# A change to a kernel

A Trainium2 kernel in raw Bass. Each change is traced through the code before it is run; then its result is given, and at the end why.

## The inputs

From the reference program:

~~~python
D_MODEL = 1024
BATCH = 1
SEQ = 1024
DEPTH = 1
GRID_W = 64
CTX_LEN = 256
D_RWKV = 512
D_CONV = 512
RWKV_HEAD = 64
RWKV_HEADS = D_RWKV // RWKV_HEAD
CONV_WIDTH = 3
LORA_W = 64
LORA_A = 64
LORA_G = 128
N_EXPERTS = 16
EC_CAPACITY = 2
D_EXPERT = 1024
NORM_EPS = 1e-6
GN_EPS = 64e-5
RWKV_COLS = 3 * D_RWKV + LORA_W + LORA_A + LORA_G
CONV_COLS = 3 * D_CONV
D_IN = RWKV_COLS + CONV_COLS
HEAD_DIM = 64
A_HEADS = D_MODEL // (2 * HEAD_DIM)
A_KV_HEADS = max(1, A_HEADS // 4)
A_WINDOW = 128
B_HEADS = D_MODEL // (2 * HEAD_DIM)
B_PATTERNS = ((128, 1), (512, 4), (2048, 16))
BLOCK = 128
ROPE_THETA = 10000.0
EPS = 1e-6
NEG = -1e30
A_WIDTH = A_HEADS * HEAD_DIM
A_KV_WIDTH = A_KV_HEADS * HEAD_DIM
B_WIDTH = B_HEADS * HEAD_DIM
MIX_WIDTH = A_WIDTH + B_WIDTH
IN_SPLITS = (A_WIDTH, A_KV_WIDTH, A_KV_WIDTH, A_WIDTH, B_WIDTH, B_WIDTH, B_WIDTH, B_WIDTH)
IN_WIDTH = sum(IN_SPLITS)
_drawn_inputs = setup_inputs
def setup_inputs(seed=0):
    out = dict(first_inputs(seed))
    for name, value in second_inputs(seed + 1).items():
        if name != "x":
            out[name + "_2"] = value
    return out
def setup_inputs(seed=0):
    import zlib
    import numpy as np
    out = dict(_drawn_inputs(seed))
    spreads = {}
    factors = {'c_ctx': 3.86,
     'norm1_g': 5.147,
     'norm2_g': 8.0,
     'w_lora_up': 22.987,
     'a0': 2.817,
     'k_k': 24.163,
     'k_a': 5.674,
     'gn_g': 64.0,
     'gn_b': 64.0,
     'final_g': 2.77,
     'norm_gain_2': 3.054,
     'q_norm_a_2': 8.0,
     'k_norm_a_2': 8.0,
     'sinks_a_2': 200.0,
     'q_norm_b_2': 8.0,
     'k_norm_b_2': 8.0}
    for name, (base, spread) in spreads.items():
        noise = np.random.default_rng([zlib.crc32(name.encode()), seed]).standard_normal(out[name].shape)
        drawn = base * np.exp(spread * noise) if base else spread * noise
        out[name] = __import__('jax').numpy.asarray(drawn.astype(out[name].dtype))
    for name, factor in factors.items():
        out[name] = (out[name] * factor).astype(out[name].dtype)
    return out
~~~

## The kernel

This version passes the check below. Parts that the changes do not touch are left out, as marked.

~~~python
from contextlib import ExitStack
import numpy as np
import concourse.bass as bass
from concourse import mybir
F32 = mybir.dt.float32
F32R = mybir.dt.float32r
U32 = mybir.dt.uint32
ALU = mybir.AluOpType
ACT = mybir.ActivationFunctionType
AX = mybir.AxisListType.X
P = 128
D = 1024
KT = D // P
T = 1024
TT = T // P
TC = 256
TA = TC + T
# ... lines 18 to 20 left out
NCH = TA // C
NCC = TC // C
HD = 64
HP = 4
# ... lines 25 to 30 stand in the diff
NEG = -1e30
LEVELS = (1, 2, 4, 8, 16, 32)
CONST_AT = {}
def _constants():
    p = np.arange(P)[:, None]
    j = np.arange(P)[None, :]
    t = np.arange(C)[None, :]
# ... lines 38 to 43 stand in the diff
        "one": np.ones((P, 1)),
# ... lines 45 to 55 left out
    at, cols = 0, []
# ... lines 57 to 89 left out
class Chain:
    def __init__(self, eng, sem):
        self.eng, self.sem, self.n = eng, sem, 0
    def __call__(self, ins):
        self.n += 1
        ins.then_inc(self.sem, 1)
        self.eng.wait_ge(self.sem, self.n)
class Shared:
    pass
def sb(nc, ctx, name, shape, dt=F32):
    return ctx.enter_context(nc.sbuf_tensor(name, shape, dt))
# ... lines 101 to 110 left out
def sems(nc, signals, *names):
    return [signals.new(n) for n in names]
def ring_sems(nc, signals, name, n):
    return [signals.new(f"{name}{i}") for i in range(n)]
def phase_project(nc, g, ctx0):
    NB = 4
    MODS = [2, 5]
    NX = TA // P
    XR, WR, SR, RR, MR = 5, 2, 3, 4, 2
# ... lines 120 to 138 left out
        hTh = sb(nc, ctx, "hT_hi", [P, KT, TA], F32R)
        hTl = sb(nc, ctx, "hT_lo", [P, KT, TA], F32R)
        sq = rest[:, 0, :]
        part = rest[:, 1, :].rearrange("p (r n) -> p r n", r=2)
        three = sb(nc, ctx, "x_rows", [P, 3, D])
        xin = [three[:, 0], three[:, 1], three[:, 2], rest[:, 2], rest[:, 3]]
        ss = sb(nc, ctx, "x_ss", [P, NX])
        rs = sb(nc, ctx, "x_rs", [P, NX])
        w = sb(nc, ctx, "w_in_ring", [P, WR, KT, P])
        wh = sb(nc, ctx, "w_in_hi", [P, SR, KT, P], F32R)
        wl = sb(nc, ctx, "w_in_lo", [P, SR, KT, P], F32R)
# ... lines 150 to 156 left out
        sig = sb(nc, ctx, "sig_c", [P, 16])
# ... lines 158 to 164 left out
        x_in = ring_sems(nc, ctx0, "pj_x_in", XR)
# ... lines 166 to 173 left out
        block = ctx.enter_context(nc.Block())
        ctx_v = g.i["ctx"].rearrange("a (t p) d -> (a t) p d", p=P)
        x_v = g.i["x"].rearrange("a (t p) d -> (a t) p d", p=P)
# ... lines 177 to 501 left out
def phase_wkv(nc, g, ctx0):
# ... lines 503 to 506 left out
    W = HP * C
# ... lines 508 to 525 left out
    HALVES = (slice(0, C), slice(C, P))
# ... lines 527 to 568 left out
        up_in, zeroed, tanh_ok, halved, fade_done, chain_v, chain_a, chain_p = sems(
            nc, ctx0, "wk_up_in", "wk_zeroed", "wk_lora_tanh", "wk_halved", "wk_faded", "wk_chain", "wk_chain_a", "wk_chain_p")
        block = ctx.enter_context(nc.Block())
# ... lines 572 to 1042 left out
def phase_heads_out(nc, g, ctx0, blocks):
# ... lines 1044 to 1046 left out
    NBANK, RING = 6, 3
    NB = len(blocks)
    ROWS_OF = {4: 0, 5: 1, 10: 0, 11: 1}
# ... lines 1050 to 1059 left out
        sq = gt
# ... lines 1061 to 1067 left out
        part = sb(nc, ctx, "ada_part", [P, 2, 512])
        w_in = ring_sems(nc, ctx0, "ada_in_second", RING)
        multiplied, taken_part, summed, taken, row_in = sems(
            nc, ctx0, "ada_multiplied", "ada_part_taken2", "ada_summed2", "ada_taken_second", "ada_row_in")
        adaw = g.i["ada_w"].rearrange("l (k p) n -> p (l k) n", p=P)
        loaded, chain_v = sems(nc, ctx0, "ho_loaded", "ho_chain")
        rk_in = ring_sems(nc, ctx0, "ho_rkv_in", 2)
        done = {k: ctx0.new(f"ho_{k}") for k in ("mean", "var", "a", "gate", "wide", "bonus")}
        free = ring_sems(nc, ctx0, "ho_bank_free", NBANK)
        lora_ok, xg_ok, picked, a_read, kk_ok, squared, inverted, raised, rks_ok, shifted = sems(
            nc, ctx0, "ho_lora", "ho_xg", "ho_picked", "ho_a_read", "ho_two_less", "ho_squared", "ho_inverted",
            "ho_raised", "ho_rks", "ho_shifted")
        block = ctx.enter_context(nc.Block())
# ... lines 1081 to 1210 left out
            def gate(i):
                act.wait_ge(done["gate"], i + 1)
                act.activation(tok(gt, i), g.ps[bank("gate", i)][:, :], ACT.Copy).then_inc(free[bank("gate", i)], 1)
# ... lines 1214 to 1314 left out
def phase_mix_out(nc, g, ctx0):
    with ExitStack() as ctx:
        wraw, g1, w_in = g.wraw, g.g1, g.w_out_in
        wh = sb(nc, ctx, "w_out_hi", [P, KT, D], F32R)
        wl = sb(nc, ctx, "w_out_lo", [P, KT, D], F32R)
# ... lines 1320 to 1322 left out
        x1 = sb(nc, ctx, "x1", [P, 2, D])
        sq = sb(nc, ctx, "x1_sq", [P, D])
        ss = sb(nc, ctx, "x1_ss", [P, TT])
        rs = sb(nc, ctx, "x1_rs", [P, TT])
        xn = sb(nc, ctx, "x1n", [P, 2, D])
        h2 = sb(nc, ctx, "h2T", [P, 2, KT, P])
        rw = sb(nc, ctx, "router", [P, KT, NE])
        aff = sb(nc, ctx, "aff", [P, TT, NE])
        mx = sb(nc, ctx, "aff_max", [P, TT])
        w_hi, w_lo, m_hi, m_lo, rw_in, chain_v, chain_a = sems(
            nc, ctx0, "mo_w_hi", "mo_w_lo", "mo_mix_hi", "mo_mix_lo", "mo_router_in", "mo_chain", "mo_chain_a")
        x_in = ring_sems(nc, ctx0, "mo_x_in", 2)
        st1 = ring_sems(nc, ctx0, "mo_x1_out", 2)
        stn = ring_sems(nc, ctx0, "mo_xn_out", 2)
        prod, x1_ok, sumsq, xn_ok, turned, h2_ok, logit, ex_ok, shifted, aff_ok, aff_t = sems(
            nc, ctx0, "mo_prod", "mo_x1", "mo_sumsq", "mo_xn", "mo_turned", "mo_h2", "mo_logits", "mo_exp", "mo_shifted",
# ... lines 1339 to 1345 stand in the diff
            sp.dma_start(x1_v[t], x1[:, t % 2, :]).then_inc(st1[t % 2], 16)
            sp.wait_ge(xn_ok, t + 1)
            sp.dma_start(xn_v[t], xn[:, t % 2, :]).then_inc(stn[t % 2], 16)
# ... lines 1349 to 1365 left out
        def _(pool):
            for t in range(TT):
                pool.wait_ge(m_hi, t + 1)
                if t >= 2:
                    pool.wait_ge(prod, t - 1)
                pool.tensor_tensor(ml[:, t % 2, 0:4, :], g.yT[:, :, t * P:(t + 1) * P], mh[:, t % 2, 0:4, :], ALU.subtract)
                pool.tensor_tensor(ml[:, t % 2, 4:8, :], g.bT[:, :, t * P:(t + 1) * P], mh[:, t % 2, 4:8, :], ALU.subtract).then_inc(m_lo, 1)
        @block.tensor
        def _(pe):
# ... lines 1375 to 1406 left out
            route(TT - 2)
# ... lines 1408 to 1414 stand in the diff
            def split_mix(t):
                if t >= 2:
                    act.wait_ge(prod, t - 1)
# ... lines 1418 to 1442 left out
        def _(dve):
# ... lines 1444 to 1470 left out
            dve.tensor_tensor(aff[:, :, :], lg, wide(mx[:, :]), ALU.subtract).then_inc(shifted, 1)
            dve.wait_ge(ex_ok, 1)
            step(dve.tensor_reduce(mx[:, :], aff[:, :, :], AX, ALU.add))
# ... lines 1474 to 1481 stand in the diff
    PART = KT // PARTS
# ... lines 1483 to 1489 left out
    with ExitStack() as ctx:
        w = sb(nc, ctx, "exp_w", [P, RING, PART, D])
        wl = sb(nc, ctx, "exp_w_lo", [P, RH, PART, D], F32R)
        wh = sb(nc, ctx, "exp_w_hi", [P, RH, PART, D], F32R)
# ... lines 1494 to 1498 left out
        hid = sb(nc, ctx, "hid", [P, D])
# ... lines 1500 to 1516 stand in the diff
        src = {"gate": g.i["exp_w_gate"], "up": g.i["exp_w_up"], "down": g.i["exp_w_down"]}
# ... lines 1518 to 1523 left out
        def _(sp):
            for n, (kind, e, h) in enumerate(loads):
                if n >= RING:
                    sp.wait_ge(lo_ok, n - RING + 1)
                sp.dma_start(w[:, n % RING, :, :], src[kind][0, e].rearrange("(k p) n -> p k n", p=P)[:, h * PART:(h + 1) * PART, :]).then_inc(w_in[n % RING], 16)
        @block.gpsimd
        def _(pool):
            def gather(e):
# ... lines 1532 to 1546 stand in the diff
            for e in range(NE):
                if e + 2 < NE:
                    gather(e + 2)
                pool.wait_ge(o_ok, e + 1)
                if e >= 1:
                    pool.wait_ge(added, 16 * e)
                pool.indirect_dma_start(g.moe, bass.IndirectOffsetOnAxis(ap=g.idxT[:, e:e + 1], axis=0), o[:, e % 2, :], None,
                                        compute_op=ALU.add).then_inc(added, 16)
            pool.wait_ge(added, 16 * NE)
        @block.tensor
        def _(pe):
# ... lines 1558 to 1573 left out
            def product(kind, e, bank, lhs_hi, lhs_lo):
                for h in range(PARTS):
                    n = place[kind, e, h]
                    pe.wait_ge(lo_ok, n + 1)
                    for k in range(PART):
                        kk = h * PART + k
                        for p, (lhs, wide) in enumerate(((lhs_lo, wh[:, n % RH]), (lhs_hi, wl[:, n % RH]), (lhs_hi, wh[:, n % RH]))):
                            for q in range(2):
                                mm = pe.matmul(g.ps[bank + q][:, :], lhs[:, kk, :], wide[:, k, q * 512:(q + 1) * 512],
# ... lines 1583 to 1590 stand in the diff
                    pe.wait_ge(xs_ok, e + 1)
                    if e >= 1:
                        pe.wait_ge(hid_ok, e)
# ... lines 1594 to 1607 left out
            def split(n):
                act.wait_ge(w_in[n % RING], 16 * (n // RING + 1))
                if n >= RH:
                    act.wait_ge(w_read, n - RH + 1)
                for k in range(PART):
                    last = act.activation(wh[:, n % RH, k, :], w[:, n % RING, k, :], ACT.Copy)
                last.then_inc(hi_ok, 1)
# ... lines 1615 to 1644 left out
        def _(dve):
            step = Chain(dve, chain_v)
            def split(n):
                dve.wait_ge(hi_ok, n + 1)
                if n >= RH:
                    dve.wait_ge(w_read, n - RH + 1)
                dve.tensor_tensor(wl[:, n % RH, :, :], w[:, n % RING, :, :], wh[:, n % RH, :, :], ALU.subtract).then_inc(lo_ok, 1)
# ... lines 1652 to 1660 left out
            for r in range(CAP // 8):
                v = vals[:, 8 * r:8 * r + 8]
                step(dve.max(v, g.affT[:, :]))
                step(dve.max_index(idx[:, 8 * r:8 * r + 8], v, g.affT[:, :]))
# ... lines 1665 to 1675 stand in the diff
                    for q in range(2):
                        s = slice(q * 512, (q + 1) * 512)
                        dve.wait_ge(sig, 2 * e + q + 1)
# ... lines 1679 to 1690 left out
                if kind == "down":
                    dve.wait_ge(w_read, n)
                    if e >= 2:
# ... lines 1694 to 1840 stand in the diff
def phase_second_project(nc, g, ctx0):
    NB = len(BLOCKS)
# ... lines 1843 to 1849 stand in the diff
        wh = sb(nc, ctx, "w2_hi", [P, SR, 512], F32R)
        wl = sb(nc, ctx, "w2_lo", [P, SR, 512], F32R)
        hss = sb(nc, ctx, "h_ss", [P, 8])
        hrs = sb(nc, ctx, "h_rs", [P, 8])
# ... lines 1854 to 1871 stand in the diff
        gates = [(n, t) for n, t in tiles if BLOCKS[n][2] in ("ga", "gb")]
# ... lines 1873 to 1876 left out
        def wait_slot(eng, q):
            if q >= SR:
                blk, k = pieces[q - SR]
                if k < KT - 1:
                    eng.wait_ge(released, (KT - 1) * blk + k + 1)
                else:
# ... lines 1883 to 1889 stand in the diff
                sp.dma_start(w[:, q % WR, 0:width(q)], g.i["w_in_2"][0, k * P:(k + 1) * P, at:at + width(q)]).then_inc(w_in[q % WR], 16)
                if q == WR - 1:
                    sp.dma_start(rope[:, :, :, :], g.i["rope"].rearrange("p (t q c) -> p t q c", t=TT, q=4)).then_inc(tab_in, 16)
                    for i, name in enumerate(("q_norm_a_2", "k_norm_a_2", "q_norm_b_2", "k_norm_b_2")):
                        sp.dma_start(gains[:, i, :], g.i[name].to_broadcast([P, HD])).then_inc(gain_in, 16)
# ... lines 1895 to 1912 stand in the diff
                    load_h(HT + 2)
                    load_h(HT + 3)
        @block.tensor
        def _(pe):
            def turn(i):
# ... lines 1918 to 1921 left out
                bank = g.ps[4 + i % 2]
# ... lines 1923 to 1932 stand in the diff
                    q = KT * blk + k
                    if t % HT == 0:
                        pe.wait_ge(w_lo, q + 1)
                    for p, (lhs, rhs) in enumerate(((hTl, wh), (hTh, wl), (hTh, wh))):
                        mm = pe.matmul(g.ps[m % 4][:, 0:cols], lhs[:, t % HT, k, :], rhs[:, q % SR, 0:cols],
                                       start=(k == 0 and p == 0), stop=(k == KT - 1 and p == 2))
                    if t % HT == HT - 1 and k < KT - 1:
                        mm.then_inc(released, 1)
# ... lines 1941 to 1946 stand in the diff
                act.wait_ge(w_in[q % WR], 16 * (q // WR + 1))
                wait_slot(act, q)
                act.activation(wh[:, q % SR, 0:width(q)], w[:, q % WR, 0:width(q)], ACT.Copy).then_inc(w_hi, 1)
            def store_gate(i):
                n, t = gates[i]
# ... lines 1952 to 1959 stand in the diff
                act.wait_ge(prod, m + 1)
# ... lines 1961 to 1968 left out
                elif kind in ("ga", "gb"):
                    i = gate_no[n, t]
                    if i >= 2:
                        act.wait_ge(g.gates_out[i % 2], 16 * (i // 2))
# ... lines 1973 to 1978 stand in the diff
# ... lines 1979 to 1981 left out
# ... lines 1982 to 1990 stand in the diff
            dve.wait_ge(tab_in, 16)
            stored = set()
            def store(i):
                if i in stored:
                    return
                stored.add(i)
                n, t = rots[i]
                kind = BLOCKS[n][2]
                dve.wait_ge(rturned, i + 1)
                k = 2 if kind == "kva" else 4
                dst = {"qa": g.qaT, "kva": g.kaT, "qb": g.qbT, "kb": g.kbT}[kind]
# ... lines 2002 to 2007 stand in the diff
                    wide = nh * HD
                    dve.wait_ge(squared, i + 1)
                    dve.tensor_reduce(hss[:, 0:nh], sq[:, 0:wide].rearrange("p (h d) -> p h d", d=HD), AX, ALU.add).then_inc(hsum, 1)
# ... lines 2011 to 2045 left out
                elif kind == "vb":
                    if t % HT == 0:
                        store(rot_no[tiles[m - 1]])
                    dve.wait_ge(prod, m + 1)
                    dve.tensor_copy(g.vb[:, t, :], bank[:, :]).then_inc(taken, 1)
                else:
# ... lines 2052 to 2057 stand in the diff
    with ExitStack() as ctx:
        bias = sb(nc, ctx, "bias_sb", [P, T + 2 * P])
# ... lines 2060 to 2067 left out
        (loaded, sunk, qk, part, maxed, exped, pturned, pcopied_v, pcopied_a, pv, chain_v, out_ok) = sems(
            nc, ctx0, "at_loaded", "at_sunk", "at_scores", "at_part", "at_max", "at_exp", "at_turned", "at_copied_v", "at_copied_a",
            "at_pv", "at_chain", "at_out")
        block = ctx.enter_context(nc.Block())
# ... lines 2072 to 2082 left out
        def split(i):
            n = keys(i)[1]
            return n if not pairs[i // 2][0] else min(4, n) if n > 4 else 0
        @block.sync
        def _(sp):
            sp.dma_start(bias[:, :], g.i["bias"]).then_inc(loaded, 16)
            sp.dma_start(sinks[:, :], g.i["sinks_a_2"].to_broadcast([P, AH])).then_inc(loaded, 16)
# ... lines 2090 to 2222 left out
        wh = sb(nc, ctx, "w_out2_hi", [P, KT, D], F32R)
        wl = sb(nc, ctx, "w_out2_lo", [P, KT, D], F32R)
# ... lines 2225 to 2229 left out
        x_in = ring_sems(nc, ctx0, "so_x_in", 2)
        g_in = ring_sems(nc, ctx0, "so_gates_in", 2)
        w_in = ring_sems(nc, ctx0, "so_w_in", 3)
        gated, w_hi, w_lo, turned, m_hi, m_lo, prod, ok = sems(
            nc, ctx0, "so_gated", "so_w_hi", "so_w_lo", "so_turned", "so_mix_hi", "so_mix_lo", "so_prod", "so_ok")
        block = ctx.enter_context(nc.Block())
# ... lines 2236 to 2248 left out
            def store(t):
                sp.wait_ge(ok, t + 1)
                sp.dma_start(out_v[t], xin[:, t % 2, :]).then_inc(g.out_done[t % 2], 16)
# ... lines 2252 to 2287 left out
        def _(act):
            def split(t):
                act.wait_ge(turned, t + 1)
                if t >= 2:
                    act.wait_ge(prod, t - 1)
                for q in range(2):
                    last = act.activation(mh[:, t % 2, 4 * q:4 * q + 4, :].rearrange("p k t -> p (k t)"), g.ps[4 + q][:, :], ACT.Copy)
                last.then_inc(m_hi, 1)
            split(0)
            for k in range(KT):
                act.wait_ge(w_in[k % 3], 16 * (k // 3 + 1))
                act.activation(wh[:, k, :], wraw[:, k % 3, :], ACT.Copy).then_inc(w_hi, 1)
            for t in range(1, TT):
                split(t)
        @block.vector
        def _(dve):
            def gate(t):
                dve.wait_ge(g_in[t % 2], 16 * (t // 2 + 1))
                if t >= 2:
                    dve.wait_ge(turned, t - 1)
                dve.tensor_tensor(mix[:, t % 2, 0:512], g.oa[:, t, :], gt[:, t % 2, 0:512], ALU.mult)
                dve.tensor_tensor(mix[:, t % 2, 512:D], g.ob[:, t, :], gt[:, t % 2, 512:D], ALU.mult).then_inc(gated, 1)
# ... lines 2310 to 2332 left out
def phase_second(nc, g, signals):
    with ExitStack() as ctx:
        g.oa = sb(nc, ctx, "heads_a", [P, TT, AH * HD])
        g.ob = sb(nc, ctx, "heads_b", [P, TT, BH * HD])
        with ExitStack() as heads:
            g.qaT = sb(nc, heads, "qaT", [P, 4, T])
            g.kaT = sb(nc, heads, "kaT", [P, AKV, T])
# ... lines 2340 to 2345 stand in the diff
        phase_second_out(nc, g, signals)
def build(nc, args, out):
    g = Shared()
    g.i = args
    g.out = out
# ... lines 2351 to 2360 stand in the diff
        a = args[name]
# ... lines 2362 to 2367 left out
    with ExitStack() as ctx:
        g.ps = [ctx.enter_context(nc.psum_tensor(f"bank{b}", [P, 512], F32)) for b in range(8)]
        g.const = sb(nc, ctx, "const", [P, NCONST])
        g.pcol = sb(nc, ctx, "pcol", [P, NROWS])
        g.pcol2 = sb(nc, ctx, "pcol2", [P, 48])
# ... lines 2373 to 2375 left out
        g.valsT = sb(nc, ctx, "valsT", [P, NE])
        g.idxT = sb(nc, ctx, "idxT", [P, NE], U32)
        g.omu = sb(nc, ctx, "omu", [P, NRW])
        g.mus = sb(nc, ctx, "mus", [P, NRW, 6])
        def c(name):
            at, n = CONST_AT[name]
            return g.const[:, at:at + n]
# ... lines 2383 to 2385 left out
        def unit(n):
# ... lines 2387 to 2400 stand in the diff
                g.xg = sb(nc, mid, "xg", [P, T])
                phase_project(nc, g, signals)
# ... lines 2403 to 2407 left out
                g.w_out_in = ring_sems(nc, signals, "mo_w_in", 3)
                phase_heads_out(nc, g, signals, range(4, 12))
# ... lines 2410 to 2416 stand in the diff
        'a_lora_up', 'k_k', 'k_a', 'r_k', 'g_lora_up', 'gn_g', 'gn_b', 'conv_w', 'w_out', 'router_w', 'exp_w_gate',
        'exp_w_up', 'exp_w_down', 'final_g', 'norm_gain_2', 'w_in_2', 'q_norm_a_2', 'k_norm_a_2', 'sinks_a_2',
# ... lines 2419 to 2435 left out
~~~

## The check

Each version is built for the chip and then run in the instruction-level simulator with its race detector on. The run must end, and the outputs must be finite and agree with the reference within bounds. A version can fail by a data race, a semaphore race, a deadlock, NaN or inf, wrong values, a read of memory that it has not written, or a refusal by the build. The simulator fills memory that was never written with NaN and refuses most reads of bytes that still belong to an earlier tile.

## Change 1, to the kernel above

~~~diff
--- before.py
+++ after.py
@@ -25,6 +25,7 @@
 NRW = 14
 NE = 16
 CAP = 128
+SECOND = 32
 KAPPA = float(np.exp(-0.5))
 EPS = 1e-6
 GN_EPS = 64e-5
@@ -38,6 +39,7 @@
     q = p % C
     parts = {
         "ident": (p == j),
+        "flip": (p + j == P - 1),
         "head": (p // C == j // C),
         "chunk": np.broadcast_to((np.arange(8 * C) % C != 0)[None, :], (P, 8 * C)),
         "eye": (q == t),
@@ -1339,7 +1341,7 @@
             "mo_aff", "mo_aff_turned")
         block = ctx.enter_context(nc.Block())
         x_v = g.i["x"].rearrange("a (t p) d -> (a t) p d", p=P)
-        x1_v = g.x1_rows.rearrange("(t p) d -> t p d", p=P)
+        x1_v = g.moe.rearrange("(t p) d -> t p d", p=P)
         xn_v = g.xn_rows.rearrange("(t p) d -> t p d", p=P)
         def store(sp, t):
             sp.wait_ge(x1_ok, t + 1)
@@ -1408,7 +1410,9 @@
             route(TT - 1)
             pe.wait_ge(aff_ok, 1)
             for t in range(TT):
-                mm = pe.transpose(g.ps[t // 4][0:NE, (t % 4) * P:(t % 4 + 1) * P], aff[:, t, :], g.c("ident"))
+                lo, rows = (t, NE) if t < TT // 2 else (t - 2, SECOND + NE)
+                mm = pe.transpose(g.ps[t // 4][0:rows, (t % 4) * P:(t % 4 + 1) * P],
+                                  aff[:, lo:t + 1, :].rearrange("p t e -> p (t e)"), g.c("ident"))
             mm.then_inc(aff_t, 1)
         @block.scalar
         def _(act):
@@ -1474,8 +1478,9 @@
             step(dve.reciprocal(mx[:, :], mx[:, :]))
             dve.tensor_tensor(aff[:, :, :], aff[:, :, :], wide(mx[:, :]), ALU.mult).then_inc(aff_ok, 1)
             dve.wait_ge(aff_t, 1)
-            dve.tensor_copy(g.affT[:, 0:512], g.ps[0][0:NE, :])
-            dve.tensor_copy(g.affT[:, 512:T], g.ps[1][0:NE, :])
+            dve.tensor_copy(g.affT[0:SECOND, :], g.ps[1][0:SECOND, :])
+            step(dve.tensor_copy(g.affT[SECOND:SECOND + NE, :], g.ps[1][SECOND:SECOND + NE, :]))
+            dve.tensor_copy(g.affT[0:NE, :], g.ps[0][0:NE, :])
 def phase_experts(nc, g, ctx0):
     RING, RH = 6, 6
     PARTS = 4
@@ -1500,17 +1505,18 @@
         hidh = sb(nc, ctx, "hidT_hi", [P, KT, P], F32R)
         hidl = sb(nc, ctx, "hidT_lo", [P, KT, P], F32R)
         o = sb(nc, ctx, "exp_out", [P, 2, D])
-        vals = sb(nc, ctx, "vals", [NE, CAP])
-        idx = sb(nc, ctx, "idx", [NE, CAP], U32)
-        idxf = sb(nc, ctx, "idxf", [NE, CAP])
-        zero = hid
+        vals = sb(nc, ctx, "vals", [SECOND + NE, CAP])
+        idx = sb(nc, ctx, "idx", [SECOND + NE, CAP], U32)
+        idxf = sb(nc, ctx, "idxf", [SECOND + NE, CAP])
+        halves = sb(nc, ctx, "top_halves", [P, 2, 2, NE])
+        taken = sb(nc, ctx, "top_taken", [P, NE])
+        offset = sb(nc, ctx, "top_offset", [P, NE])
         w_in = ring_sems(nc, ctx0, "ex_w_in", RING)
         x_in = ring_sems(nc, ctx0, "ex_x_in", 2)
-        (w_read, hi_ok, lo_ok, xs_t, xs_put, xs_hi, xs_ok, sig, gs, hid_ok, hid_t, hid_hi, hidT_ok, o_ok, added, zeroed,
-         z_ok, top, top_t, picked, chain_v) = sems(
+        (w_read, hi_ok, lo_ok, xs_t, xs_put, xs_hi, xs_ok, sig, gs, hid_ok, hid_t, hid_hi, hidT_ok, o_ok, added, top, top_t, later, flipped, picked, chain_v) = sems(
             nc, ctx0, "ex_w_read", "ex_w_hi", "ex_w_lo", "ex_xs_turned", "ex_xs_put", "ex_xs_hi", "ex_xsT", "ex_sig",
-            "ex_gs", "ex_hid", "ex_hid_turned", "ex_hid_hi", "ex_hidT", "ex_out", "ex_added", "ex_zeroed", "ex_zero_row",
-            "ex_top", "ex_top_turned", "ex_picked", "ex_chain")
+            "ex_gs", "ex_hid", "ex_hid_turned", "ex_hid_hi", "ex_hidT", "ex_out", "ex_added",
+            "ex_top", "ex_top_turned", "ex_later", "ex_flipped", "ex_picked", "ex_chain")
         block = ctx.enter_context(nc.Block())
         def after(kind, e):
             return place[kind, e, PARTS - 1] + 1
@@ -1532,15 +1538,9 @@
                 if e >= 2:
                     pool.wait_ge(xs_t, e - 1)
                 pool.indirect_dma_start(xs[:, e % 2, :], None, g.xn_rows, bass.IndirectOffsetOnAxis(ap=g.idxT[:, e:e + 1], axis=0)).then_inc(x_in[e % 2], 16)
-            pool.memset(zero[:, :], 0.0).then_inc(z_ok, 1)
-            pool.wait_ge(z_ok, 1)
-            moe_v = g.moe.rearrange("(t p) d -> t p d", p=P)
-            for t in range(TT):
-                pool.dma_start(moe_v[t], zero[:, :]).then_inc(zeroed, 16)
             for n in range(RH):
                 pool.wait_ge(hi_ok, n + 1)
                 pool.tensor_tensor(wl[:, n, :, :], w[:, n, :, :], wh[:, n, :, :], ALU.subtract).then_inc(lo_ok, 1)
-            pool.wait_ge(zeroed, 16 * TT)
             pool.wait_ge(picked, 1)
             gather(0)
             gather(1)
@@ -1583,8 +1583,12 @@
                                                start=(kk == 0 and p == 0), stop=(kk == KT - 1 and p == 2))
                     mm.then_inc(w_read, 1)
             pe.wait_ge(top, 1)
-            pe.transpose(g.ps[7][:, 0:NE], vals[:, :], g.c("ident")[0:NE, 0:NE])
-            pe.transpose(g.ps[7][:, NE:2 * NE], idxf[:, :], g.c("ident")[0:NE, 0:NE]).then_inc(top_t, 1)
+            rows = SECOND + NE
+            pe.transpose(g.ps[7][:, 0:rows], vals[:, :], g.c("ident")[0:rows, 0:rows])
+            pe.transpose(g.ps[7][:, rows:2 * rows], idxf[:, :], g.c("ident")[0:rows, 0:rows]).then_inc(top_t, 1)
+            pe.wait_ge(later, 1)
+            pe.matmul(g.ps[6][:, 0:2 * NE], g.c("flip"), halves[:, 1].rearrange("p a e -> p (a e)"),
+                      start=True, stop=True).then_inc(flipped, 1)
             turn_xs(0)
             for e in range(NE + 1):
                 if e < NE:
@@ -1665,11 +1669,19 @@
                 step(dve.match_replace(g.affT[:, :], v, g.affT[:, :], -1.0))
             dve.tensor_copy(idxf[:, :], idx[:, :]).then_inc(top, 1)
             dve.wait_ge(top_t, 1)
-            dve.tensor_copy(g.valsT[:, :], g.ps[7][:, 0:NE])
-            dve.tensor_copy(g.idxT[:, :], g.ps[7][:, NE:2 * NE]).then_inc(picked, 1)
+            turned = g.ps[7][:, 0:2 * (SECOND + NE)].rearrange("p (a n) -> p a n", a=2)
+            dve.tensor_copy(halves[:, 1], turned[:, :, SECOND:SECOND + NE]).then_inc(later, 1)
+            step(dve.tensor_copy(halves[:, 0], turned[:, :, 0:NE]))
+            dve.wait_ge(flipped, 1)
+            value, index = g.ps[6][:, 0:NE], g.ps[6][:, NE:2 * NE]
+            dve.tensor_tensor(taken[:, :], halves[:, 0, 0], value, ALU.is_ge)
+            step(dve.scalar_tensor_tensor(offset[:, :], halves[:, 0, 1], -float(T // 2), index, ALU.add, ALU.subtract))
+            dve.tensor_tensor(g.valsT[:, :], halves[:, 0, 0], value, ALU.max)
+            step(dve.tensor_tensor(offset[:, :], offset[:, :], taken[:, :], ALU.mult))
+            step(dve.scalar_tensor_tensor(offset[:, :], index, float(T // 2), offset[:, :], ALU.add, ALU.add))
+            dve.tensor_copy(g.idxT[:, :], offset[:, :]).then_inc(picked, 1)
             split_xs(0)
             dve.wait_ge(lo_ok, RH)
-            dve.wait_ge(zeroed, 16 * TT)
             for n in range(1, len(loads) + 1):
                 kind, e = tasks.get(n, ("", 0))
                 if kind == "gate":
@@ -1694,147 +1706,13 @@
                         dve.wait_ge(added, 16 * (e - 1))
                     for q in range(2):
                         s = slice(q * 512, (q + 1) * 512)
-                        last = dve.tensor_scalar(o[:, e % 2, s], g.ps[6 + q][:, :], g.valsT[:, e:e + 1], None, ALU.mult)
+                        last = dve.scalar_tensor_tensor(o[:, e % 2, s], g.ps[6 + q][:, :], g.valsT[:, e:e + 1], g.g2[:, s], ALU.mult, ALU.mult)
                     last.then_inc(o_ok, 1)
                 turned = 0 if (kind, e) == ("up", 0) else e + 1 if kind == "down" and e + 1 < NE else -1
                 if turned >= 0:
                     split_hid(turned)
                 if n + RH - 1 < len(loads):
                     split(n + RH - 1)
-def phase_combine(nc, g, ctx0):
-    XR = 4
-    with ExitStack() as ctx:
-        x1 = sb(nc, ctx, "cb_x1", [P, XR, D])
-        mo = sb(nc, ctx, "cb_moe", [P, 3, D])
-        sq = sb(nc, ctx, "cb_sq", [P, D])
-        fg = sb(nc, ctx, "final_row", [P, D])
-        ss = sb(nc, ctx, "cb_ss", [P, 2, TT])
-        rs = sb(nc, ctx, "cb_rs", [P, 2, TT])
-        xn = sb(nc, ctx, "cb_xn", [P, 2, D])
-        whole = sb(nc, ctx, "cb_whole", [P, 3, KT, P])
-        hh = sb(nc, ctx, "cb_hi", [P, 2, KT, P], F32R)
-        hl = sb(nc, ctx, "cb_lo", [P, 2, KT, P], F32R)
-        ins = ring_sems(nc, ctx0, "cb_x1_in", XR)
-        mins = ring_sems(nc, ctx0, "cb_moe_in", 3)
-        outs, h_out = g.combined, g.h_out
-        (row_in, gated, x2_ok, rooted, ok, rooted2, scaled, turned, put_v, put_a, h_hi, h_lo, chain_v, chain_a) = sems(
-            nc, ctx0, "cb_row", "cb_gated", "cb_x2", "cb_rooted", "cb_ok", "cb_rooted2", "cb_scaled", "cb_turned",
-            "cb_put_v", "cb_put_a", "cb_h_hi", "cb_h_lo", "cb_chain", "cb_chain_a")
-        block = ctx.enter_context(nc.Block())
-        x1_v = g.x1_rows.rearrange("(t p) d -> t p d", p=P)
-        mo_v = g.moe.rearrange("(t p) d -> t p d", p=P)
-        @block.sync
-        def _(sp):
-            def load(t):
-                if t >= XR:
-                    sp.wait_ge(outs[t % XR], 16 * (t // XR))
-                    sp.wait_ge(scaled, t - XR + 1)
-                sp.dma_start(x1[:, t % XR, :], x1_v[t]).then_inc(ins[t % XR], 16)
-                if t >= 3:
-                    sp.wait_ge(x2_ok, t - 2)
-                sp.dma_start(mo[:, t % 3, :], mo_v[t]).then_inc(mins[t % 3], 16)
-            for i in range(TT + 2):
-                if i < TT:
-                    load(i)
-                if i == 0:
-                    sp.dma_start(fg[:, :], g.i["final_g"].rearrange("(a d) -> a d", a=1).to_broadcast([P, D])).then_inc(row_in, 16)
-                if 2 <= i < TT + 2:
-                    sp.wait_ge(ok, i - 1)
-                    sp.dma_start(g.x2_rows[i - 2], x1[:, (i - 2) % XR, :]).then_inc(outs[(i - 2) % XR], 16)
-            for r in range(XR):
-                sp.wait_ge(outs[r], 16 * (TT // XR))
-        @block.gpsimd
-        def _(pool):
-            def gate(t):
-                pool.wait_ge(mins[t % 3], 16 * (t // 3 + 1))
-                pool.tensor_tensor(mo[:, t % 3, :], mo[:, t % 3, :], g.g2[:, :], ALU.mult).then_inc(gated, 1)
-            gate(0)
-            for i in range(TT + 3):
-                if i + 1 < TT:
-                    gate(i + 1)
-                if i >= 3:
-                    n = i - 3
-                    pool.wait_ge(h_hi, n + 1)
-                    if n >= 2:
-                        pool.wait_ge(h_out[n % 2], 32 * (n // 2))
-                    pool.tensor_tensor(hl[:, n % 2, :, :], whole[:, n % 3, :, :], hh[:, n % 2, :, :], ALU.subtract).then_inc(h_lo, 1)
-        @block.tensor
-        def _(pe):
-            for t in range(TT):
-                pe.wait_ge(scaled, t + 1)
-                if t >= 2:
-                    pe.wait_ge(put_v, t - 1)
-                    pe.wait_ge(put_a, t - 1)
-                for k in range(KT):
-                    mm = pe.transpose(g.ps[2 * (t % 2) + k // 4][:, (k % 4) * P:(k % 4 + 1) * P], xn[:, t % 2, k * P:(k + 1) * P], g.c("ident"))
-                mm.then_inc(turned, 1)
-        @block.scalar
-        def _(act):
-            def root(t, j, done):
-                act.wait_ge(x2_ok if j == 0 else ok, t + 1)
-                act.activation(sq[:, :], x1[:, t % XR, :], ACT.Square, accum_out=ss[:, j, t:t + 1]).then_inc(chain_a, 1)
-                root.n += 1
-                act.wait_ge(chain_a, root.n)
-                act.activation(rs[:, j, t:t + 1], ss[:, j, t:t + 1], ACT.Sqrt, scale=1.0 / D, bias=g.c("eps")).then_inc(done, 1)
-            def store(t):
-                act.wait_ge(h_lo, t + 1)
-                act.dma_start(g.h3[0, t], hh[:, t % 2, :, :].bitcast(F32).rearrange("p k t -> p (k t)")).then_inc(h_out[t % 2], 16)
-                act.dma_start(g.h3[1, t], hl[:, t % 2, :, :].bitcast(F32).rearrange("p k t -> p (k t)")).then_inc(h_out[t % 2], 16)
-            root.n = 0
-            for i in range(TT + 3):
-                if i < TT:
-                    root(i, 0, rooted)
-                if 1 <= i < TT + 1:
-                    root(i - 1, 1, rooted2)
-                if i >= 4:
-                    store(i - 4)
-                if i >= 3:
-                    t = i - 3
-                    act.wait_ge(turned, t + 1)
-                    if t >= 3:
-                        act.wait_ge(h_lo, t - 2)
-                    for k in range(4, 8):
-                        last = act.activation(whole[:, t % 3, k, :], g.ps[2 * (t % 2) + 1][:, (k - 4) * P:(k - 3) * P],
-                                              ACT.Identity, scale=g.pcol2[:, 16 + k:17 + k])
-                    last.then_inc(put_a, 1)
-                    act.wait_ge(put_a, t + 1)
-                    act.wait_ge(put_v, t + 1)
-                    if t >= 2:
-                        act.wait_ge(h_out[t % 2], 32 * (t // 2))
-                    act.activation(hh[:, t % 2, :, :], whole[:, t % 3, :, :], ACT.Copy).then_inc(h_hi, 1)
-            store(TT - 1)
-            for r in range(2):
-                act.wait_ge(h_out[r], 32 * (TT // 2))
-        @block.vector
-        def _(dve):
-            step = Chain(dve, chain_v)
-            dve.wait_ge(row_in, 16)
-            for i in range(TT + 3):
-                if i < TT:
-                    dve.wait_ge(gated, i + 1)
-                    dve.wait_ge(ins[i % XR], 16 * (i // XR + 1))
-                    dve.tensor_tensor(x1[:, i % XR, :], x1[:, i % XR, :], mo[:, i % 3, :], ALU.add).then_inc(x2_ok, 1)
-                if 1 <= i < TT + 1:
-                    t = i - 1
-                    dve.wait_ge(rooted, t + 1)
-                    step(dve.reciprocal(rs[:, 0, t:t + 1], rs[:, 0, t:t + 1]))
-                    dve.scalar_tensor_tensor(x1[:, t % XR, :], x1[:, t % XR, :], rs[:, 0, t:t + 1], fg[:, :], ALU.mult, ALU.mult).then_inc(ok, 1)
-                if 2 <= i < TT + 2:
-                    t = i - 2
-                    dve.wait_ge(rooted2, t + 1)
-                    if t >= 2:
-                        dve.wait_ge(turned, t - 1)
-                    step(dve.reciprocal(rs[:, 1, t:t + 1], rs[:, 1, t:t + 1]))
-                    dve.tensor_scalar(xn[:, t % 2, :], x1[:, t % XR, :], rs[:, 1, t:t + 1], None, ALU.mult).then_inc(scaled, 1)
-                if i >= 3:
-                    t = i - 3
-                    dve.wait_ge(turned, t + 1)
-                    if t >= 3:
-                        dve.wait_ge(h_lo, t - 2)
-                    for k in range(4):
-                        last = dve.tensor_scalar(whole[:, t % 3, k, :], g.ps[2 * (t % 2)][:, k * P:(k + 1) * P],
-                                                 g.pcol2[:, 16 + k:17 + k], None, ALU.mult)
-                    last.then_inc(put_v, 1)
 BLOCKS = [(0, 512, "qa"), (512, 256, "kva"), (768, 512, "ga"), (1280, 512, "qb"), (1792, 512, "kb"), (2304, 512, "vb"),
           (2816, 512, "gb")]
 AH, AKV, BH = 8, 2, 8
@@ -1843,7 +1721,9 @@
     HT = TT // 2
     tiles = [(n, half * HT + t) for half in range(2) for n in range(NB) for t in range(HT)]
     pieces = [(half * NB + n, k) for half in range(2) for n in range(NB) for k in range(KT)]
-    WR, SR = 6, 14
+    WR, SR = 4, 14
+    AT = {HT: 2 * HT, HT + 1: 2 * HT + 2, HT + 2: 5 * HT, HT + 3: 5 * HT + 2}
+    LATER = {m: t for t, m in AT.items()}
     with ExitStack() as ctx:
         hTh = sb(nc, ctx, "h3_hi", [P, HT, KT, P], F32R)
         hTl = sb(nc, ctx, "h3_lo", [P, HT, KT, P], F32R)
@@ -1854,18 +1734,35 @@
         A, B = (x[:, :, :].rearrange("p t n -> p (t n)") for x in (g.oa, g.ob))
         w = A[:, 0:WR * 512].rearrange("p (r n) -> p r n", r=WR)
         gt = A[:, WR * 512:(WR + 2) * 512].rearrange("p (r n) -> p r n", r=2)
+        ng = A[:, (WR + 2) * 512:(WR + 4) * 512].rearrange("p (a n) -> p a n", a=2)
+        free = slice(T // 2, T)
+        x = [g.qaT[:, 0:2, free], g.qaT[:, 2:4, free], g.qbT[:, 0:2, free], g.qbT[:, 2:4, free]]
+        xn = [g.kbT[:, 0:2, free], g.kbT[:, 2:4, free]]
+        fg = g.kaT[:, 0:2, free]
+        ss = sb(nc, ctx, "cb_ss", [P, 2, TT])
+        rs = sb(nc, ctx, "cb_rs", [P, 2, TT])
         rope = B[:, 0:1024].rearrange("p (t q c) -> p t q c", t=TT, q=4)
         gains = B[:, 1024:1280].rearrange("p (i d) -> p i d", d=HD)
         sq = B[:, 1280:1792]
         qn = B[:, 1792:2816].rearrange("p (r n) -> p r n", r=2)
         qr = B[:, 2816:3840].rearrange("p (r n) -> p r n", r=2)
         h_in = ring_sems(nc, ctx0, "sp_h_in", HT)
+        x_in = ring_sems(nc, ctx0, "cb_x_in", HT)
+        x_later = ring_sems(nc, ctx0, "cb_x_later_in", HT)
+        x2_out = ring_sems(nc, ctx0, "cb_x2_stored", HT)
+        rows_in, h_out, rooted, ok, rooted2, scaled, turned, h_hi, h_lo, chain_a = sems(
+            nc, ctx0, "cb_rows_in", "cb_h_stored", "cb_rooted", "cb_x2", "cb_rooted2", "cb_scaled", "cb_turned", "cb_h_hi",
+            "cb_h_lo", "cb_chain_a")
         w_in = ring_sems(nc, ctx0, "sp_w_in", WR)
         w_hi, w_lo, released = sems(nc, ctx0, "sp_w_hi", "sp_w_lo", "sp_w_read")
         (tab_in, gain_in, prod, squared, hroot, hsum, taken, rot, rturned, rput, chain_v, sig_ok, chain_p) = sems(
             nc, ctx0, "sp_tab_in", "sp_gain_in", "sp_prod", "sp_squared", "sp_hroot", "sp_hsum", "sp_taken", "sp_rot",
             "sp_rturned", "sp_rput", "sp_chain", "sp_sig", "sp_chain_p")
         block = ctx.enter_context(nc.Block())
+        x_v = g.moe.rearrange("(t p) (a n) -> t p a n", p=P, a=2)
+        x2_v = g.x2_rows.rearrange("t p (a n) -> t p a n", a=2)
+        def parts_of(t):
+            return (hTh[:, t], hTl[:, t]) if t < HT else (g.hh[:, :, :], g.hl[:, :, :])
         ROT = ("qa", "kva", "qb", "kb")
         rots = [(n, t) for n, t in tiles if BLOCKS[n][2] in ROT]
         rot_no = {x: i for i, x in enumerate(rots)}
@@ -1883,7 +1780,10 @@
                     eng.wait_ge(prod, HT * (blk + 1))
         @block.sync
         def _(sp):
+            sp.dma_start(x[0], x_v[0]).then_inc(x_in[0], 16)
             for q, (blk, k) in enumerate(pieces):
+                if 1 <= q < HT:
+                    sp.dma_start(x[q], x_v[q]).then_inc(x_in[q], 16)
                 if q >= WR:
                     sp.wait_ge(w_lo, q - WR + 1)
                 at = BLOCKS[blk % NB][0]
@@ -1895,18 +1795,35 @@
         @block.gpsimd
         def _(pool):
             def load_h(t):
-                if t >= HT:
-                    pool.wait_ge(prod, HT * (NB - 1) + t - HT + 1)
+                pool.wait_ge(h_out, 32 * (t - HT + 1))
+                pool.wait_ge(prod, HT * (NB - 1) + t - HT + 1)
                 for part, dst in ((0, hTh), (1, hTl)):
-                    pool.dma_start(dst[:, t % HT, :, :].rearrange("p k t -> p (k t)"), g.h3[part, t]).then_inc(h_in[t % HT], 16)
-            for t in range(HT):
-                load_h(t)
-            pool.wait_ge(w_lo, KT)
+                    pool.dma_start(dst[:, t % HT, :, :].rearrange("p k t -> p (k t)"), g.h3[part, t - HT]).then_inc(h_in[t % HT], 16)
+            def store_x2(t):
+                pool.wait_ge(ok, t + 1)
+                pool.dma_start(x2_v[t], x[t % HT]).then_inc(x2_out[t % HT], 16)
+            def load_x(t):
+                pool.wait_ge(x2_out[t % HT], 16)
+                pool.wait_ge(scaled, t - HT + 1)
+                pool.dma_start(x[t % HT], x_v[t]).then_inc(x_later[t % HT], 16)
+            def store_h(t):
+                pool.wait_ge(h_lo, t + 1)
+                for part, src in ((0, g.hh), (1, g.hl)):
+                    pool.dma_start(g.h3[part, t - HT], src[:, :, :].bitcast(F32).rearrange("p k t -> p (k t)")).then_inc(h_out, 16)
             for q, (blk, k) in enumerate(pieces):
-                if q < KT:
-                    continue
                 pool.wait_ge(w_hi, q + 1)
+                wait_slot(pool, q)
                 pool.tensor_tensor(wl[:, q % SR, 0:width(q)], w[:, q % WR, 0:width(q)], wh[:, q % SR, 0:width(q)], ALU.subtract).then_inc(w_lo, 1)
+                if blk == 1 and k < HT:
+                    store_x2(k)
+                if blk == 1 and k >= HT:
+                    load_x(k)
+                for t, m in AT.items():
+                    at = KT * (m // HT + 1) + 2 * (m % HT)
+                    if q == at + 2:
+                        store_x2(t)
+                    if q == at + 5:
+                        store_h(t)
                 if blk == NB and k in (2, 5):
                     load_h(HT + k // 3)
                 if blk == NB and k == KT - 1:
@@ -1923,10 +1840,23 @@
                 for k in range(4 if BLOCKS[n][2] != "kva" else 2):
                     mm = pe.transpose(bank[:, k * P:(k + 1) * P], qr[:, i % 2, k * P:(k + 1) * P], g.c("ident"))
                 mm.then_inc(rturned, 1)
+            def turn_rows(t):
+                pe.wait_ge(scaled, t + 1)
+                if t >= 1:
+                    pe.wait_ge(h_lo, t)
+                v = xn[t % 2].rearrange("p a (k n) -> p a k n", n=P)
+                for k in range(KT):
+                    mm = pe.transpose(g.ps[6 + k // 4][:, (k % 4) * P:(k % 4 + 1) * P], v[:, k // 4, k % 4], g.c("ident"))
+                mm.then_inc(turned, 1)
+            turn_rows(0)
             for m, (n, t) in enumerate(tiles):
                 blk, cols = m // HT, BLOCKS[n][1]
-                if n == 0:
-                    pe.wait_ge(h_in[t % HT], 32 * (t // HT + 1))
+                if m < HT:
+                    pe.wait_ge(h_lo, t + 1)
+                    if t + 1 < HT:
+                        turn_rows(t + 1)
+                elif n == 0:
+                    pe.wait_ge(h_in[t % HT], 32)
                 if m >= 4:
                     pe.wait_ge(taken, m - 3)
                 for k in range(KT):
@@ -1941,6 +1871,8 @@
                 mm.then_inc(prod, 1)
                 if m >= 2 and tiles[m - 2] in rot_no:
                     turn(rot_no[tiles[m - 2]])
+                if m - 1 in LATER:
+                    turn_rows(LATER[m - 1])
         @block.scalar
         def _(act):
             def split(q):
@@ -1952,8 +1884,34 @@
                 act.wait_ge(taken, tiles.index((n, t)) + 1)
                 act.dma_start(g.gates[t][:, (0 if BLOCKS[n][2] == "ga" else 512):(512 if BLOCKS[n][2] == "ga" else D)],
                               gt[:, i % 2, :]).then_inc(g.gates_out[i % 2], 16)
-            for q in range(KT):
-                split(q)
+            def root(t, j):
+                act.wait_ge(ok, t + 1) if j else act.wait_ge((x_in if t < HT else x_later)[t % HT], 16)
+                if not j and t >= 2:
+                    act.wait_ge(turned, t - 1)
+                act.activation(xn[t % 2], x[t % HT], ACT.Square, accum_out=ss[:, j, t:t + 1]).then_inc(chain_a, 1)
+                root.n += 1
+                act.wait_ge(chain_a, root.n)
+                act.activation(rs[:, j, t:t + 1], ss[:, j, t:t + 1], ACT.Sqrt, scale=1.0 / D, bias=g.c("eps")).then_inc(rooted2 if j else rooted, 1)
+            def high(t):
+                act.wait_ge(turned, t + 1)
+                if t > HT:
+                    act.wait_ge(h_out, 32 * (t - HT))
+                for i in range(2):
+                    last = act.activation(parts_of(t)[0][:, 4 * i:4 * i + 4, :], g.ps[6 + i][:, :].rearrange("p (k t) -> p k t", t=P), ACT.Copy)
+                last.then_inc(h_hi, 1)
+            root.n = 0
+            act.dma_start(fg, g.i["final_g"].rearrange("(b a n) -> b a n", b=1, a=2).to_broadcast([P, 2, 512])).then_inc(rows_in, 16)
+            act.dma_start(ng, g.i["norm_gain_2"].rearrange("b (a n) -> b a n", a=2).to_broadcast([P, 2, 512])).then_inc(rows_in, 16)
+            for i in range(HT + 2):
+                if i < HT:
+                    root(i, 0)
+                if 1 <= i < HT + 1:
+                    root(i - 1, 1)
+                if i < 4:
+                    split(2 * i)
+                    split(2 * i + 1)
+                if i >= 2:
+                    high(i - 2)
             for m, (n, t) in enumerate(tiles):
                 kind = BLOCKS[n][2]
                 bank = g.ps[m % 4]
@@ -1973,6 +1931,11 @@
                     act.activation(gt[:, i % 2, :], bank[:, :], ACT.Sigmoid).then_inc(sig_ok, 1)
                 if m >= 1 and tiles[m - 1] in gate_no:
                     store_gate(gate_no[tiles[m - 1]])
+                if m - 2 in LATER:
+                    high(LATER[m - 2])
+                if m in LATER:
+                    root(LATER[m], 0)
+                    root(LATER[m], 1)
                 for k in {0: (0, 1, 2), 1: (3, 4, 5), 2: (6, 7), 3: ()}[m % HT]:
                     if m // HT + 1 < 2 * NB:
                         split(KT * (m // HT + 1) + k)
@@ -1982,9 +1945,28 @@
         @block.vector
         def _(dve):
             step = Chain(dve, chain_v)
-            for q in range(KT):
-                dve.wait_ge(w_hi, q + 1)
-                dve.tensor_tensor(wl[:, q, :], w[:, q % WR, :], wh[:, q, :], ALU.subtract).then_inc(w_lo, 1)
+            def final_norm(t):
+                dve.wait_ge(rooted, t + 1)
+                step(dve.reciprocal(rs[:, 0, t:t + 1], rs[:, 0, t:t + 1]))
+                dve.scalar_tensor_tensor(x[t % HT], x[t % HT], rs[:, 0, t:t + 1], fg, ALU.mult, ALU.mult).then_inc(ok, 1)
+            def second_norm(t):
+                dve.wait_ge(rooted2, t + 1)
+                step(dve.reciprocal(rs[:, 1, t:t + 1], rs[:, 1, t:t + 1]))
+                dve.scalar_tensor_tensor(xn[t % 2], x[t % HT], rs[:, 1, t:t + 1], ng, ALU.mult, ALU.mult).then_inc(scaled, 1)
+            def low(t):
+                dve.wait_ge(h_hi, t + 1)
+                for i in range(2):
+                    hi, lo = (h[:, 4 * i:4 * i + 4, :] for h in parts_of(t))
+                    last = dve.tensor_tensor(lo, g.ps[6 + i][:, :].rearrange("p (k t) -> p k t", t=P), hi, ALU.subtract)
+                last.then_inc(h_lo, 1)
+            dve.wait_ge(rows_in, 32)
+            for i in range(HT + 2):
+                if i < HT:
+                    final_norm(i)
+                if 1 <= i < HT + 1:
+                    second_norm(i - 1)
+                if i >= 2:
+                    low(i - 2)
             dve.wait_ge(gain_in, 64)
             for i in (0, 2):
                 step(dve.tensor_scalar(gains[:, i, :], gains[:, i, :], HD ** -0.5, None, ALU.mult))
@@ -2002,6 +1984,10 @@
                 dve.tensor_copy(dst[:, :, t * P:(t + 1) * P], g.ps[4 + i % 2][:, 0:k * P].rearrange("p (k t) -> p k t", k=k)).then_inc(rput, 1)
             for m, (n, t) in enumerate(tiles):
                 kind, bank = BLOCKS[n][2], g.ps[m % 4]
+                if m == HT * NB:
+                    for i in range(HT):
+                        dve.wait_ge(x2_out[i], 32)
+                    dve.wait_ge(h_out, 32 * HT)
                 if kind in gain_of:
                     i = rot_no[n, t]
                     nh = 2 if kind == "kva" else 8
@@ -2052,6 +2038,11 @@
                     i = gate_no[n, t]
                     dve.wait_ge(sig_ok, i + 1)
                     dve.tensor_tensor(gt[:, i % 2, :], gt[:, i % 2, :], bank[:, :], ALU.mult).then_inc(taken, 1)
+                if m - 2 in LATER:
+                    low(LATER[m - 2])
+                if m in LATER:
+                    final_norm(LATER[m])
+                    second_norm(LATER[m])
 def phase_second_attend(nc, g, ctx0):
     pairs = [(0, hp, t) for hp in range(AH // 2) for t in range(TT)] + [(1, hp, t) for t in range(TT) for hp in range(BH // 2)]
     NPAIR = len(pairs)
@@ -2340,6 +2331,10 @@
             g.qbT = sb(nc, heads, "qbT", [P, 4, T])
             g.kbT = sb(nc, heads, "kbT", [P, 4, T])
             g.va = sb(nc, heads, "va", [P, TT, AKV * HD])
+            with ExitStack() as early:
+                sb(nc, early, "first_vb", [P, TT // 2, BH * HD])
+                g.hh = sb(nc, early, "later_hi", [P, KT, P], F32R)
+                g.hl = sb(nc, early, "later_lo", [P, KT, P], F32R)
             g.vb = sb(nc, heads, "vb", [P, TT, BH * HD])
             phase_second_project(nc, g, signals)
             phase_second_attend(nc, g, signals)
@@ -2351,10 +2346,9 @@
     g.rkv = nc.dram_tensor("rkv_scratch", [NCH, P, 4, HP, C], F32).ap()
     g.vt = nc.dram_tensor("v_turned", [TA, 2 * HP * C], F32).ap()
     g.xn_rows = nc.dram_tensor("xn_rows", [T, D], F32).ap()
-    g.h3 = nc.dram_tensor("h3_tiles", [2, TT, P, D], F32).ap()
+    g.h3 = nc.dram_tensor("h3_tiles", [2, TT // 2, P, D], F32).ap()
     g.gates = nc.dram_tensor("gates", [TT, P, D], F32).ap()
     g.moe = nc.dram_tensor("moe_rows", [T, D], F32).ap()
-    g.x1_rows = nc.dram_tensor("x1_rows", [T, D], F32).ap()
     x2 = nc.dram_tensor("x2_rows", [T, D], F32).ap()
     g.x2_rows = x2.rearrange("(t p) d -> t p d", p=P)
     def flat(name):
@@ -2387,14 +2381,12 @@
             return g.pcol2[:, 24 + 8 * n:32 + 8 * n]
         g.c, g.p, g.unit = c, p, unit
         lasting = Signals(nc)
-        g.combined = ring_sems(nc, lasting, "combined", 4)
-        g.h_out = ring_sems(nc, lasting, "h3_stored", 2)
         g.gates_out = ring_sems(nc, lasting, "gates_stored", 2)
         g.out_done = ring_sems(nc, lasting, "out_done", 2)
         signals = Signals(nc)
         with ExitStack() as first:
             g.g2 = sb(nc, first, "g2_row", [P, D])
-            g.affT = sb(nc, first, "affT", [NE, T])
+            g.affT = sb(nc, first, "affT", [SECOND + NE, T // 2])
             with ExitStack() as mid:
                 g.bT = sb(nc, mid, "bT", [P, 4, T])
                 g.lora = sb(nc, mid, "lora", [P, TA])
@@ -2410,7 +2402,6 @@
                 phase_mix_out(nc, g, signals)
             signals.clear()
             phase_experts(nc, g, signals)
-            phase_combine(nc, g, signals)
         signals.clear()
         phase_second(nc, g, signals)
 _INS = ['x', 'c', 'ctx', 'c_ctx', 'ada_w', 'ada_b', 'norm1_g', 'norm2_g', 'w_in', 'shift_mu', 'w0', 'w_lora_up', 'a0',
~~~

### Trace

1. The diff in order.
   - Constants: `SECOND = 32`, new "flip".
   - mix_out: x1 rows stored in `g.moe`; transposes into ps[0]/ps[1] with 16 or 48 rows; `g.affT` becomes [48, 512].
   - experts: `vals/idx/idxf` 48 rows; new `halves`, `taken`, `offset`, `later`, `flipped`; matmul into ps[6]; zeroing removed; output scaled by `g.g2`.
   - `phase_combine` removed, its norms moved into second_project: ring WR 4, overlays `x`, `xn`, `fg`, `ng`, ps[6]/ps[7], `h_out`, `x2_out`, `x_later`, all low parts of w on the pool.
   - second: `g.hh/g.hl` under `vb`; h3 halved; x1_rows and lasting semaphores dropped.

2. Affinity layout. For t = 0..3, `lo = t`, rows 16, ps[0]. For t = 4, `aff[:, 2:5]` is 48 columns, so rows 32..47 are tile 4; t = 7 uses tiles 5..7. Rows 16..31 hold finite older tiles. Are all 48 rows of affT written? Rows 0..31 and 32..47 come from ps[1], then rows 0..15 are overwritten from ps[0] after `step`. Yes, and the overwrite is ordered.

3. Top 128. Each half gives 128 descending values over 512 columns. The flip matmul puts later[127-i] beside early[i], and the maximum of each pair is the top 128 of the union. Index: (a - 512 - b)*taken + b + 512 gives a when taken is 1 and b + 512 otherwise. That is right, indices up to 511 are exact, and the 128 rows are distinct, as the Trainium skill requires of an indirect scatter.

4. Operands and order there. `turned` covers 96 columns, all written by two transposes before `top_t`. `value` and `index` are the only PSUM inputs of their instructions. `halves[:, 1]` is complete at `later` before PE reads it; DVE then writes `halves[:, 0]`, which is disjoint. PE writes ps[6] while DVE reads ps[7]: different banks. `taken` is written before a stepped instruction, so the multiply is covered.

5. Removed zeroing. Does any accumulate hit unwritten DRAM? moe now holds x1 from `st1` stores. Their final wait is in left-out lines, but nothing printed alters it, and the block ends before experts. Scatter e waits `added >= 16*e`, and the pool ends on 16*NE. `g.g2` lives in `first` and is applied to each expert output, so moe ends as x1 + g2*sum.

6. Space and overlays in second. A has 4096 columns: w 0:2048, gt 2048:3072, ng 3072:4096, exact. `first_vb` is 8192 bytes, hh and hl 4096 each, 16384 together, equal to `vb`; so hh/hl lie under vb tiles 4..7. Growth is 512 bytes of const and 128 of ss/rs, while affT shrinks by 2048 in the earlier phases. No total can be formed.

7. Prologue. ACT i=0: root(0,0), split 0, 1. i=1: root(1,0), root(0,1) on ok 1, split 2, 3. DVE second_norm(0) gives scaled 1, PE turned 1. i=2: root(2,0) needs turned 1, then high(0); DVE low(0) gives h_lo 1. PE m=0: turn_rows(1) needs scaled 2, already possible, giving turned 2, which root(3,0) needs. Splits 6, 7 follow, so PE's wait on w_lo 8 is met. PE m=1 and m=2 begin with turn_rows(2) and turn_rows(3) before the `turn(0)` at m=2 that needs DVE's main loop. Does that loop start? low(3) needs turned 4, issued at the start of m=2. It does.

8. Weight ring of 4. sp load q waits w_lo q-3; slot q-4 has then been read by the pool, and by ACT through w_hi. The new `wait_slot(pool, q)` repeats what ACT waited for. No cycle.

9. Later tiles. AT is {4:8, 5:10, 6:20, 7:22}. load_x(4..7) at q=12..15 waits x2_out 16 and scaled t-3, so slot t%4 is free. m=8: ACT root(4,0), root(4,1), then splits 24..26; pool at q=26 waits ok 5, which DVE gives at m=8. q=29 waits h_lo 5, from DVE m=10, which needs turned 5 from PE m=9; PE through m=11 uses only q up to 23. ACT's split 30 waits for release by PE m=11, which waits only taken 8. No cycle.

10. q=33 waits h_lo 6 from DVE m=12, and PE m=12 needs w_lo 32, already given. q=53 waits h_lo 7 at m=22; q=57 waits h_lo 8 at m=24, where PE needs w_lo 56. Both are satisfied.

11. Can xn or ps[6]/ps[7] be overwritten early? root(t,0) waits turned t-1, so PE has finished tile t-2 in that xn slot. turn_rows(t) waits h_lo t, so ACT and DVE have both read the banks; low follows high by `h_hi`, so the two readers do not collide. high(5) waits h_out 32 before rewriting hh; high(6) waits 64 and high(7) 96.

12. Is a h_out threshold ambiguous? store_h(t+1) follows h_lo, which follows high(t+1), which waited for every earlier store. Before store_h(7) the count is 96. load_h(4), (5), (6) at 32, 64, 96 are already guaranteed, and load_h(7) needs the full 128. The Trainium skill warns about two DMAs in flight sharing a semaphore; the pair inside one tile is only awaited at its full 32.

13. Overlay end. Tiles t >= 4 of qaT, kaT, qbT, kbT and vb are first written at m=28 or later. DVE there waits x2_out 32 on four rings and h_out 128. h_out 128 implies h_lo 8 and PE's read of xn; fg and ng were last read at m=22. Tile stores before m=28 touch columns 0:512 only, and vb tiles 0..3 lie under `first_vb`.

14. Reload of hT. load_h(4) waits prod 25, the last gb tile using slot 0; the others wait 26..28. PE at m=28 waits h_in 32. x2_rows is complete before DVE leaves.

15. Weighing. No fault follows from the printed lines. The riskiest access is the first write to the upper halves of the head tensors and vb over x, xn, hh; the DVE waits at `m == HT * NB` close it. Remaining doubt is SBUF space and left-out users of the removed names. The forecast is a pass.

Verdict before the run: it passes the check (chance of passing: 77 in 100).

### Result

The version passed the check. It also gave the right result on a Trainium2 chip.

## Why change 1 passed

A near version deadlocked:

~~~text
DeadlockException: Deadlock detected!
simulate(): machine quiescent with 12 timeline(s) still parked — deadlock:
  Core 0: ACT waits for DVE, DVE waits for ACT.
  Core 0: ACT is stuck at I-22762 (Activation, kernel.py:1926): sp_hsum (Sem142) is 8 and must be >= 9. DVE I-23476 (TensorReduce, kernel.py:2001) would add 1, but comes 2 instructions after I-23473, where DVE is stuck; 23 more instructions would add to it.
  Core 0: DVE is stuck at I-23473 (TensorTensor, kernel.py:1960): cb_h_hi (Sem127) is 5 and must be >= 6. ACT I-22768 (Activation, kernel.py:1900) would add 1, but comes 4 instructions after I-22762, where ACT is stuck; 2 more instructions would add to it.
[cut]
~~~

From that version to this one:

~~~diff
--- before.py
+++ after.py
@@ -1870,8 +1870,8 @@
                         mm.then_inc(released, 1)
                 mm.then_inc(prod, 1)
+                if m >= 2 and tiles[m - 2] in rot_no:
+                    turn(rot_no[tiles[m - 2]])
                 if m - 1 in LATER:
                     turn_rows(LATER[m - 1])
-                if m >= 2 and tiles[m - 2] in rot_no:
-                    turn(rot_no[tiles[m - 2]])
         @block.scalar
         def _(act):
@@ -1989,9 +1989,4 @@
                         dve.wait_ge(x2_out[i], 32)
                     dve.wait_ge(h_out, 32 * HT)
-                if m - 2 in LATER:
-                    low(LATER[m - 2])
-                if m in LATER:
-                    final_norm(LATER[m])
-                    second_norm(LATER[m])
                 if kind in gain_of:
                     i = rot_no[n, t]
@@ -2044,4 +2039,9 @@
                     dve.wait_ge(sig_ok, i + 1)
                     dve.tensor_tensor(gt[:, i % 2, :], gt[:, i % 2, :], bank[:, :], ALU.mult).then_inc(taken, 1)
+                if m - 2 in LATER:
+                    low(LATER[m - 2])
+                if m in LATER:
+                    final_norm(LATER[m])
+                    second_norm(LATER[m])
 def phase_second_attend(nc, g, ctx0):
     pairs = [(0, hp, t) for hp in range(AH // 2) for t in range(TT)] + [(1, hp, t) for t in range(TT) for hp in range(BH // 2)]
~~~

The easiest place to break was the interleaving of the later tiles' norms with the head rotation. At m = 12 the tile is the first "qb" tile, rotation number 8, and `LATER[10]` is 5.

On DVE the passing version runs the whole tile body first, with the `dve.tensor_reduce(hss...)` that increments `hsum`. Only at the end of the iteration does it run `low(LATER[m - 2])`, that is `low(5)`, which waits for `h_hi` 6. ACT runs `high(LATER[m - 2])` late in its own iteration, after its rotation work, so both engines take the two exchanges in the same order.

The near version had `low(LATER[m - 2])` ahead of `if kind in gain_of:`. The message shows the result. DVE is stuck with cb_h_hi at 5, needing 6. ACT is stuck with sp_hsum at 8, needing 9. Each one's increment stands later in the other's program: I-23476 is 2 instructions past I-23473, and I-22768 is 4 past I-22762.

The deciding rule comes from the code and the message: each engine stays at an unmet wait, so two engines deadlock when each stands at a wait whose increment comes later in the other's program than the wait where the other is stuck. The other calls of `low` in the main loop, at m = 10, 22 and 24, fall on "ga", "vb" and "gb" tiles, which have no `hsum` exchange.

The trace in hindsight. The forecast was right. Steps 7 to 10 weighed liveness, 9 and 10 for the later tiles, with steps 11 to 13 for reuse of the overlays. 

Step 10 placed `h_lo` 6 at DVE m = 12 but did not set `low(5)` against the `hsum` exchange of that same tile, which is where the near version stopped. ACT's wait on `hsum` is in left-out lines, so the no-cycle finding there rested partly on unseen code. Step 5 rested on a left-out final wait for the `st1` stores, as it said.

The result settles the doubts about SBUF space and about left-out users of the removed names.

To carry over. When work with its own handshake is inserted into a loop in which two engines already exchange semaphores, list both exchanges in each engine's program order for every tile kind where they meet, and check that the two engines never each wait ahead of the increment that the other is waiting for.
